# A change to a kernel

A Trainium2 kernel in raw Bass. Each change is traced through the code before it is run; then its result is given, and at the end why.

## The inputs

From the reference program:

~~~python
D_MODEL = 1024
BATCH = 1
SEQ = 256
DEPTH = 2
N_MIXERS = 4
GROUP_WIDTH = D_MODEL // N_MIXERS
HEAD_DIM = 64
N_GROUP_HEADS = GROUP_WIDTH // HEAD_DIM
D_FF = 4 * D_MODEL
N_MOD = 6
RMS_EPS = 1e-6
NEG_INF = -1e30
ROPE_THETA = 500000.0
ROPE_DIM = HEAD_DIM // 4
CONV_WIDTH = 3
CMP_BLOCK = 32
CMP_STRIDE = 16
CMP_HIDDEN = 2 * HEAD_DIM
SLC_BLOCK = 64
N_SLC = 16
N_INIT_BLOCKS = 1
N_LOCAL_BLOCKS = 2
FORCE_BONUS = 1e4
WINDOW = 512
Q_BLOCK = 128
N_BRANCH = 3
GLA_DK = HEAD_DIM // 2
GLA_DV = HEAD_DIM
GLA_RANK = 16
GLA_TAU = 16.0
GLA_CHUNK = 64
GMLP_CHUNK = 128
GMLP_DIM = GROUP_WIDTH // N_GROUP_HEADS
SPLIT_SIZES = (
    GROUP_WIDTH, GROUP_WIDTH, GROUP_WIDTH,
    GROUP_WIDTH, 2 * N_BRANCH * HEAD_DIM, N_BRANCH * N_GROUP_HEADS,
    N_GROUP_HEADS * GLA_DK, N_GROUP_HEADS * GLA_DK,
    N_GROUP_HEADS * GLA_DV, N_GROUP_HEADS * GLA_DV, GLA_RANK,
    GROUP_WIDTH, GROUP_WIDTH,
)
D_IN_PROJ = sum(SPLIT_SIZES)
N_EVEN = (DEPTH + 1) // 2
N_ODD = DEPTH // 2
def setup_inputs(seed=0):
    out = dict(first_inputs(seed))
    for name, value in second_inputs(seed + 1).items():
        if name != "x":
            out[name + "_2"] = value
    return out
def setup_inputs(seed=0):
    import zlib
    import numpy as np
    out = dict(_drawn_inputs(seed))
    spreads = {}
    factors = {'cmp_pos': 3.625,
     'gdn_a_log_2': 4.105,
     'gdn_dt_bias_2': 3.112,
     'gdn_norm_2': 6.528,
     'sb_q_norm_2': 8.0,
     'sb_k_norm_2': 8.0}
    for name, (base, spread) in spreads.items():
        noise = np.random.default_rng([zlib.crc32(name.encode()), seed]).standard_normal(out[name].shape)
        drawn = base * np.exp(spread * noise) if base else spread * noise
        out[name] = __import__('jax').numpy.asarray(drawn.astype(out[name].dtype))
    for name, factor in factors.items():
        out[name] = (out[name] * factor).astype(out[name].dtype)
    return out
~~~

## The kernel

This version passes the check below. Parts that the changes do not touch are left out, as marked.

~~~python
from contextlib import ExitStack
import numpy as np
from concourse import mybir
F32 = mybir.dt.float32
F32R = mybir.dt.float32r
I32 = mybir.dt.int32
ALU = mybir.AluOpType
ACT = mybir.ActivationFunctionType
AX = mybir.AxisListType
P = 128
SEQ = 256
D = 1024
KD = D // P
# ... lines 14 to 24 left out
LHS_AT, TEMP_AT, SPLIT_AT = 8200, 10248, 12304
# ... lines 26 to 31 left out
UNITS = ((0, 1), (2, 3), (4, 5), (6,), (7,))
# ... lines 33 to 61 left out
    l, at = q // 6, q % 6 * D
    name, i = ("w_mod", l) if l < 2 else ("ada_w_2", l - 2)
    return [("features", name, i, at + 2 * P * kk) for kk in range(KD // 2)]
def mods_beside(name):
# ... lines 66 to 70 left out
    if kind == "mixed" and l == 0:
# ... lines 72 to 85 left out
def plan():
    phases = [(("start", 0), [("mod", s) for q in mods_beside(("start", 0)) for s in mod_slots(q)])]
    for l, kind in enumerate(LAYERS):
# ... lines 89 to 94 left out
        if kind == "mix":
            first, others = merge(outs[:1], ("mixed", l)), [("gemm", s) for s in outs[1:3]]
            phases.append((("mixed", l), first + [("mod", s) for q in mods_beside(("mixed", l)) for s in mod_slots(q)] + others))
# ... lines 98 to 102 left out
def pack_stream(inputs):
    slots = [s for _, items in plan() for _, s in items]
    out = np.zeros((len(slots), P, SLOT), np.float32)
    for n, s in enumerate(slots):
# ... lines 107 to 151 left out
    where, at = {}, 0
# ... lines 153 to 165 left out
        after = x["norm_g"][l, 1::2].reshape(2, KD, P) if l < 2 else np.ones((2, KD, P), np.float32)
# ... lines 167 to 187 left out
class Signal:
    def __init__(self, sem):
        self.sem, self.base, self.made = sem, 0, 0
    def one(self):
        self.made += 1
        return self.sem, 1
    def dma(self):
        self.made += 16
        return self.sem, 16
    def at(self, n):
        return self.sem, self.base + n
# ... lines 199 to 201 left out
def build(nc, stream, small, const, rows, x_in, pos_in, out, SM, CT):
    with ExitStack() as ctx:
# ... lines 204 to 237 left out
        asp = nc.alloc_sbuf_tensor_at("acts_hi_lo", [P, 2, 2, 2, SEQ], F32R, offset=base + 4 * LHS_AT)
# ... lines 239 to 267 left out
        rows_no = {n: a for a, n in enumerate(rows_slots)}
        state = {"issued": 0, "consumed": 0, "split": 0}
        items_of = dict(phases)
        def phase_slots(name):
            n0, items = state["consumed"] - state["split"], items_of[name]
            state["consumed"] = n0 + len(items)
            state["split"] = 0
            return list(range(n0, n0 + len(items)))
        def slots_to_split():
            n0 = state["consumed"]
            state["split"] = PRE
            state["consumed"] += PRE
            return list(range(n0, n0 + PRE))
        def load_weights(sp):
            while state["issued"] < len(flat) and state["issued"] - RING < state["consumed"]:
                n = state["issued"]
# ... lines 284 to 287 left out
                state["issued"] += 1
# ... lines 289 to 300 left out
        acts_hi, acts_lo = sig("acts_hi_ready"), sig("acts_lo_ready")
# ... lines 302 to 318 left out
        def split_hi(act, n):
            wait_slot(act, n)
            g = product_no[n]
            for half, at, released, ready in ((0, 0, half_multiplied, half_hi_ready), (1, HALF, multiplied, hi_ready)):
                if g >= 2:
                    act.wait_ge(released.sem, g - 1)
                act.activation(wsp[:, g % 2, 0, at:at + HALF], ring[:, n % RING, at:at + HALF], ACT.Copy).then_inc(*ready.one())
        def split_lo(dve, n):
            g = product_no[n]
            for half, at, ready, done in ((0, 0, half_hi_ready, (half_lo_ready.sem, 1)), (1, HALF, hi_ready, (used["dve"], 1))):
                dve.wait_ge(ready.sem, g + 1)
                dve.tensor_tensor(wsp[:, g % 2, 1, at:at + HALF], ring[:, n % RING, at:at + HALF],
                                  wsp[:, g % 2, 0, at:at + HALF].bitcast(F32), ALU.subtract).then_inc(*done)
        def mod_sums(dve, order, n, q, kk):
            wait_slot(dve, n)
            if q == 12 and kk == 0:
                dve.wait_ge(sig("cond2_ready").sem, 1)
# ... lines 336 to 356 left out
        def slots_of(name):
            n0, items = phase_slots(name)[0], items_of[name]
            mod, todo, seen = mods_beside(name), [], 0
            state["cmp"] = [n0 + d for d, (what, _) in enumerate(items) if what == "cmp"]
# ... lines 361 to 369 left out
        def gemm_phase(blk, name, token_major, evac, pairs=None, split_next=None, beside=None, banks=4, split_weights=False):
# ... lines 371 to 378 left out
            h_hi, h_lo = state["h_hi"], state["h_lo"]
# ... lines 380 to 387 left out
            following = slots_to_split() if split_weights or split_next is not None else []
# ... lines 389 to 395 left out
            def _(pe):
                work = pe_beside and pe_beside(pe)
                for i, n in enumerate(gemm):
# ... lines 399 to 401 left out
                    for k in range(KD):
                        if k == 0:
                            pe.wait_ge(half_lo_ready.sem, product_no[n] + 1)
# ... lines 405 to 423 left out
            def _(act):
                def take(i):
                    if pairs and i % 2:
                        return
                    act.wait_ge(multiplied.sem, first_product + i + 1)
                    evac(act, i, PS[:, i % banks, :]).then_inc(*taken.one())
                work = act_beside and act_beside(act)
                for i, n in enumerate(gemm):
                    if i >= PRE:
                        split_hi(act, n)
# ... lines 434 to 438 left out
                for n in following:
                    split_hi(act, n)
# ... lines 441 to 443 left out
            def _(pool):
# ... lines 445 to 447 left out
                if split_next is not None:
                    pool.wait_ge(*bank_taken(2 * PRE - 1 if pairs else PRE - 1))
                    split_acts(pool, split_next, following)
            @blk.vector
            def _(dve):
                order = Order(dve, "dve_order")
                work = dve_beside and dve_beside(dve, order)
                def pair(i):
                    if pairs and i % 2:
                        dve.wait_ge(multiplied.sem, first_product + i + 1)
# ... lines 458 to 460 left out
                for what, n, q, kk in todo:
# ... lines 462 to 464 left out
                    if i >= PRE:
                        split_lo(dve, n)
# ... lines 467 to 471 left out
                for n in following:
                    split_lo(dve, n)
                pair(n_pe - 1)
                rest(work)
            state["taken"] = [bank_taken(i) for i in range(n_pe)]
# ... lines 477 to 490 left out
        def norm_of(l, half, updated):
# ... lines 492 to 497 left out
            state["h_hi"] = [hd.at(k + 1) for k in range(KD)]
            state["h_lo"] = [ld.at(k + 1) for k in range(KD)]
# ... lines 500 to 520 left out
            def dve_scale(dve):
                dve.wait_ge(*rx.at(1))
                for k in range(KD + 1):
# ... lines 524 to 526 left out
                    if k:
                        dve.wait_ge(*hd.at(k))
                        dve.scalar_tensor_tensor(lo[:, k - 1, :], tmp[:, (k - 1) % 4, :], mods[:, q, k - 1:k],
                                                 hi[:, k - 1, :].bitcast(F32), ALU.add, ALU.subtract).then_inc(*ld.one())
            return pe_part, (act_root, act_scale), (dve_root, dve_scale)
        def start_phase(blk):
            _, todo = slots_of(("start", 0))
            following = slots_to_split()
# ... lines 535 to 543 left out
            def _(act):
# ... lines 545 to 552 left out
                for u, tiles in enumerate(UNITS):
                    k0, k1 = tiles[0], tiles[-1] + 1
                    act.wait_ge(*tr.at(k0 // 2 + 1))
                    act.activation(X[:, k0:k1, :], PS[:, k0 // 2, k0 % 2 * SEQ:k0 % 2 * SEQ + (k1 - k0) * SEQ].rearrange(
                        "p (k t) -> p k t", t=SEQ), ACT.Copy).then_inc(*xt.one())
                norm[1][0](act)
                for n in following:
                    split_hi(act, n)
# ... lines 561 to 573 left out
            def _(dve):
# ... lines 575 to 579 left out
                for q, (quarter, dst) in enumerate(((0.25, 2), (0.0, 3))):
# ... lines 581 to 590 left out
                    last = dve.tensor_scalar(rot[:, dst, :, :], a, -3.1415925, None, ALU.max)
                    if q == 0:
                        order(last)
                    else:
                        last.then_inc(*angles.one())
# ... lines 596 to 601 left out
                for n in following:
                    split_lo(dve, n)
                norm[2][1](dve)
            close()
        def split_acts(pool, lhs, slots, before=0, ready=None):
            for i, n in list(enumerate(slots))[before:]:
                a = rows_no[n]
                for g, released in enumerate((half_multiplied, multiplied)):
                    if ready:
                        pool.wait_ge(*ready[2 * i + g])
                    if a >= 2:
                        pool.wait_ge(released.sem, product_no[rows_slots[a - 2]] + 1)
                    src = lhs[:, 2 * i + g, :]
                    pool.tensor_copy(asp[:, a % 2, 0, g, :], src).then_inc(*acts_hi.one())
                    pool.wait_ge(acts_hi.sem, 2 * a + g + 1)
                    pool.tensor_tensor(asp[:, a % 2, 1, g, :], src, asp[:, a % 2, 0, g, :].bitcast(F32),
                                       ALU.subtract).then_inc(*acts_lo.one())
        def rows_half(pe, n, g, y_of, fresh):
            w_hi, w_lo = halves_of(n, "rows")
            a = rows_no[n]
            a_hi, a_lo = asp[:, a % 2, 0, :, :], asp[:, a % 2, 1, :, :]
            pe.wait_ge(acts_lo.sem, 2 * a + g + 1)
            if g:
                pe.wait_ge(used["dve"], ordinal[n][1])
            else:
                pe.wait_ge(half_lo_ready.sem, product_no[n] + 1)
            for k in range(KD):
                for j, (w, x) in enumerate(pieces(w_hi, w_lo, a_hi, a_lo)):
                    mm = pe.matmul(y_of(k), w[:, g, k * P:(k + 1) * P], x[:, g, :],
                                   start=fresh and g + j == 0 and (k % 2 == 0 or k == KD - 1), stop=False, skip_group_check=True)
            mm.then_inc(*(multiplied if g else half_multiplied).one())
        def rows_gemm_phase(blk, name, l, lhs, half, acts_split=0, acts_ready=None, next_norm=None, fresh=True):
            split_before = state["split"]
            slots, todo = slots_of(name)
# ... lines 636 to 639 left out
            following = slots_to_split() if next_norm else []
# ... lines 641 to 643 left out
            last, n_units = len(slots) - 1, len(UNITS)
            unit_ends = {tiles[-1]: u for u, tiles in enumerate(UNITS)}
            def y_of(k, n=1):
# ... lines 647 to 649 left out
            before = state.pop("taken", None)
# ... lines 651 to 654 left out
            def _(pool):
                split_acts(pool, lhs, slots, acts_split, acts_ready)
            @blk.tensor
            def _(pe):
                for i, n in enumerate(slots):
                    w_hi, w_lo = halves_of(n, "rows")
                    a = rows_no[n]
                    pe.wait_ge(acts_lo.sem, 2 * a + (2 if i == last else 1))
                    a_hi, a_lo = asp[:, a % 2, 0, :, :], asp[:, a % 2, 1, :, :]
                    pe.wait_ge(half_lo_ready.sem, product_no[n] + 1)
                    if i == last:
                        pe.wait_ge(used["dve"], ordinal[n][1])
                    for g, k in sorted(((g, k) for g in range(2) for k in range(KD)), key=lambda o: o[::-1] if i == last else o):
# ... lines 668 to 670 left out
                        if i < last and g == 1 and k == 0:
                            mm.then_inc(*half_multiplied.one())
                            pe.wait_ge(used["dve"], ordinal[n][1])
                            pe.wait_ge(acts_lo.sem, 2 * a + 2)
                        for j, (w, x) in enumerate(pieces(w_hi, w_lo, a_hi, a_lo)):
                            mm = pe.matmul(y_of(k), w[:, g, k * P:(k + 1) * P], x[:, g, :],
                                           start=fresh and i + g + j == 0 and (k % 2 == 0 or k == KD - 1),
                                           stop=i == last and g == 1 and j == 2, skip_group_check=True)
                        if i == last and g == 0 and k == KD - 1:
                            mm.then_inc(*half_multiplied.one())
                        if i == last and g == 1 and k in unit_ends:
# ... lines 682 to 691 left out
            def wait_unit(eng, u):
                if u < n_units - 1:
                    eng.wait_ge(*bd.at(u + 1))
                else:
                    eng.wait_ge(multiplied.sem, product_no[slots[-1]] + 1)
            @blk.scalar
            def _(act):
                for n in slots[split_before:] + following:
                    split_hi(act, n)
                if normed:
                    for u, tiles in enumerate(UNITS):
# ... lines 703 to 705 left out
                        act.activation(sq[:, u % 2, 0:len(tiles) * SEQ], y_of(tiles[0], len(tiles)), ACT.Square).then_inc(*ysq.one())
                        for k in tiles:
                            ins = act.activation(z[:, k, :], y_of(k), ACT.Copy, scale=mods[:, gate, k:k + 1])
# ... lines 709 to 714 left out
            def _(dve):
                order = Order(dve, "dve_order")
                i = 0
                for what, n, q, kk in todo:
# ... lines 719 to 721 left out
                    if i >= split_before:
                        split_lo(dve, n)
                    i += 1
                for n in following:
                    split_lo(dve, n)
# ... lines 727 to 730 left out
                for u, tiles in enumerate(UNITS):
# ... lines 732 to 740 left out
                    for k in tiles:
                        ins = dve.scalar_tensor_tensor(X[:, k, :], y_of(k), mods[:, gate, k:k + 1], X[:, k, :], ALU.mult, ALU.add)
# ... lines 743 to 745 left out
            state["x_ready"] = [xu.at(u + 1) for u, tiles in enumerate(UNITS) for _ in tiles]
            close()
        def ffn_phases(blk, l):
            U = area(0, FF1 // P, SEQ) if l < 2 else area(0, FF2 // P, SEQ)
            tmp = area(TEMP_AT, 2, 512)
            if l < 2:
# ... lines 752 to 758 left out
                acts_ready = [t for t in state["taken"] for _ in range(2)]
            else:
                swiglu_phase(blk, l, U, tmp)
                acts_ready = [t for t in state["taken"][1::2] for _ in range(2)]
            rows_gemm_phase(blk, ("down", l), l, U, 1, acts_split=PRE, acts_ready=acts_ready,
# ... lines 764 to 779 left out
        def mix_layer(l):
# ... lines 781 to 784 left out
            oT = area(5920, KD, SEQ)
            def evac(act, i, bank):
                halves = bank.rearrange("p (g c) -> p g c", g=2)
                if i == 0:
                    act.activation(lrT[0:16, :], bank[0:16, 256:512], ACT.Copy).then_inc(*sig("lr_copied").one())
                    act.wait_ge(*sig("lr_copied").at(1))
                    return act.activation(lkT, bank[:, 0:256], ACT.Copy)
                if i == 1:
                    return act.activation(area(1536, 2, SEQ), halves, ACT.Copy)
                if i in CONV:
                    at = CONV[i]
                    return act.activation(convT[:, at:at + 2, :], halves, ACT.Copy)
                dst = {4: QK[:, :, 0:256], 5: QK[:, :, 256:512], 11: VN[:, :, 0:140], 6: MU, 2: MV, 3: LV, 7: LG}[i]
                return act.activation(dst, halves[:, :, 0:dst.shape[2]], ACT.Silu if i == 7 else ACT.Copy)
# ... lines 799 to 801 left out
            def proj(blk):
                nsa_pe, nsa_act, blocks, rotation = nsa_inputs(l, kvcT, QK, VN)
                pe, act, dve, pool = short_mixers(l, convT, lqT, lkT, lrT, LV, LG, MU, MV, oT, blocks, rotation)
                gemm_phase(blk, ("proj", l), token_major, evac, banks=3, split_weights=True,
                           beside=(side_by_side(pe, nsa_pe), side_by_side(act, nsa_act), dve, pool))
            return proj, lambda blk: nsa_out_phase(blk, l, VN, oT), oT[:, 2:4, :]
# ... lines 808 to 828 left out
        def nsa_inputs(l, kvcT, QK, VN):
# ... lines 830 to 837 left out
            state["nsa"] = {"kv": kv_sb.at(2), "turned": qtk.at(3), "gate": gd.at(1)}
# ... lines 839 to 848 left out
            def rotation(pool, order):
                pool.wait_ge(*taken.at(6))
                order(pool.tensor_copy(QKR, QK))
                for m in range(TT):
# ... lines 853 to 856 left out
                    for sign, a, b2, o in ((ALU.subtract, 0, 8, 0), (ALU.add, 8, 0, 8)):
# ... lines 858 to 864 left out
            def pe_beside(pe):
                cmp_slots = state["cmp"]
# ... lines 867 to 902 left out
            def act_beside(act):
                for i in range(12):
                    if i == 8:
                        act.wait_ge(used["pe"], ordinal[state["cmp"][1]][1])
                        act.activation(hid[0:32, :], PS[0:32, 3, 0:P], ACT.Silu).then_inc(*hid_sb.one())
                        act.wait_ge(*qt.at(1))
                        act.activation(qT, PS[:, 4, :].rearrange("p (k t) -> p k t", k=2), ACT.Copy).then_inc(*qtk.one())
                    if i == 9:
                        act.wait_ge(*ht.at(1))
                        act.activation(hidT, PS[:, 3, P:P + 32].rearrange("p (j n) -> p j n", j=2), ACT.Copy).then_inc(*hid_sb.one())
                    if i == 10:
                        act.wait_ge(*kv_ps.at(1))
                        act.activation(kcT[:, 0:CMP_N], PS[:, 3, 160:160 + CMP_N], ACT.Copy).then_inc(*kv_sb.one())
                        act.activation(vc[0:CMP_N, :], PS[0:CMP_N, 3, 192:256], ACT.Copy).then_inc(*kv_sb.one())
                    if i == 11:
                        for j, bank, dst in ((0, 4, qrT), (1, 3, krT)):
                            act.wait_ge(*qt.at(j + 2))
                            act.activation(dst, PS[:, bank, :].rearrange("p (k t) -> p k t", k=2), ACT.Copy).then_inc(*qtk.one())
# ... lines 921 to 925 left out
        def short_mixers(l, convT, lqT, lkT, lrT, LV, LG, MU, MV, oT, blocks, rotation):
            S = 8192
# ... lines 928 to 937 left out
            on = area(S + 2560, TT, 256)
# ... lines 939 to 954 left out
            state["shorts_mixed"] = {"banks": done.at(2), 2: done.at(2), 3: done.at(1), 0: done.at(3)}
            def pool_beside(pool):
                order = Order(pool, "pool_order")
                pool.memset(qz, 0.0).then_inc(*zz.one())
                if l == 0:
                    pool.wait_ge(sig("layer0_inputs").sem, 32)
# ... lines 961 to 972 left out
            def dve_beside(dve, order):
                for _ in range(3):
                    yield
                if l == 0:
                    dve.wait_ge(sig("layer0_inputs").sem, 32)
# ... lines 978 to 986 left out
                order(dve.tensor_tensor(d4, c4, c4[:, :, 32:33].broadcast_to((P, 4, 64)), ALU.subtract))
                dve.tensor_tensor(w_.rearrange("p (n t) -> p n t", n=4), c4,
                                  c4[:, :, 63:64].broadcast_to((P, 4, 64)), ALU.subtract).then_inc(*dd.one())
# ... lines 990 to 993 left out
                dve.tensor_tensor(df, V8, bc(stat[:, 8:16], HD), ALU.subtract).then_inc(*dfr.one())
# ... lines 995 to 1034 left out
                on8 = on.rearrange("p m (h v) -> p (m h) v", v=HD)
                order(dve.tensor_tensor(on8, PS[:, 7, :].rearrange("p (a v) -> p a v", v=HD), bc(stat[:, 0:8], HD), ALU.mult))
                dve.wait_ge(*taken.at(8))
                dve.tensor_tensor(on, on, LG, ALU.mult).then_inc(*onr.one())
                yield
                dve.wait_ge(*ft.at(1))
                dve.tensor_copy(oT[:, 6:8, :], PS[:, 6, :].rearrange("p (k t) -> p k t", k=2)).then_inc(*done.one())
                dve.wait_ge(*ft.at(2))
                dve.tensor_copy(oT[:, 4:6, :], PS[:, 5, :].rearrange("p (k t) -> p k t", k=2)).then_inc(*done.one())
                yield
                dve.wait_ge(*taken.at(11))
                z, y = convT[:, 4:6, :], oT[:, 0:2, :]
# ... lines 1047 to 1055 left out
            def act_beside(act):
# ... lines 1057 to 1072 left out
                for m in range(TT):
                    act.wait_ge(*ap_.at(m + 1))
                    act.activation(att[:, m, :, :], PS[:, 6 + m, :].rearrange("p (h t) -> p h t", h=4),
                                   ACT.Copy).then_inc(*at_.one())
# ... lines 1077 to 1083 left out
            def pe_beside(pe):
# ... lines 1085 to 1087 left out
                if l == 0:
                    pe.wait_ge(sig("layer0_inputs").sem, 32)
# ... lines 1090 to 1129 left out
                pe.wait_ge(*onr.at(1))
                transposes(pe, lambda i: g[:, i % 2, i // 2 * P:i // 2 * P + P], 4, 6, ft)
                pe.wait_ge(*onr.at(2))
                transposes(pe, lambda i: on[:, i % 2, i // 2 * P:i // 2 * P + P], 4, 5, ft)
            return pe_beside, act_beside, dve_beside, pool_beside
        def nsa_out_phase(blk, l, VN, oT):
            slots, todo = slots_of(("mixed", l))
            following = slots_to_split()
            v = nsa_views()
            kcT, vc, gate, wgt, mx, sm, sc, mxc, rsc = (v[n] for n in ("kcT", "vc", "gate", "wgt", "mx", "sm", "sc", "mxc", "rsc"))
            qT, qrT, krT = v["qT"], v["qrT"], v["krT"]
            S1 = heads[:, 0:2048].rearrange("p (b e k t) -> p b e k t", b=2, e=2, k=2)
            S0 = heads[:, 2048:3072].rearrange("p (b e k t) -> p b e k t", b=2, e=2, k=2)
            pTs = [unloaded(1536, 4, P), unloaded(2048, 4, P), unloaded(2688, 4, P), unloaded(3200, 4, P),
                   heads[:, 3072:3584].rearrange("p (a k) -> p a k", a=4), heads[:, 3584:4096].rearrange("p (a k) -> p a k", a=4)]
            pcT, O, tmp = area(3872, 8, P), area(4896, TT, 256), area(5408, TT, 256)
            sq, gr = area(TEMP_AT, 4, 2, SEQ), stat[:, 64:72]
            groups = (2, 3, 0, 1)
            scale = HD ** -0.5
            ready, taken = state.pop("nsa"), state.pop("taken")
            mixed = state.pop("shorts_mixed")
            cs, sd, ex, pc, pct, pcs, oc = (sig(n) for n in (
                "cmp_scores", "cmp_shifted", "cmp_exp", "cmp_probs", "cmp_probs_T", "cmp_probs_T_taken", "cmp_out"))
            ws, wt, mxd, pe_, ptp, pta, ptd, ob = (sig(n) for n in (
                "scores_in_psum", "scores_taken", "row_max", "probs_ready", "probs_T_in_psum", "probs_T_taken_act", "probs_T_taken", "attn_out"))
            fin, ft, nt = sig("outputs_ready"), sig("outputs_turned"), sig("nsa_mixed")
            gsq, gsum, grt, grc, gsp, on = (sig(n) for n in (
                "y_squares", "y_square_sums", "y_roots", "y_rstd", "y_rstd_spread", "group_normed"))
            blocks = [(b, m, h, kt) for b in range(2) for m in range(TT) for h in range(4) for kt in range(m + 1)]
            turn = (1, 2, 0, 4, 5, 3)
            by_act = (1, 2, 4, 5, 3)
# ... lines 1161 to 1166 stand in the diff
            def turned_taken(eng, q):
                if q in by_act:
                    eng.wait_ge(*pta.at(by_act.index(q) + 1))
                else:
                    eng.wait_ge(*ptd.at(1))
            @blk.sync
            def _(sp):
                load_weights(sp)
            @blk.tensor
            def _(pe):
                def scores(r):
                    b, m, e = rounds[r]
                    bank, width = score_bank[r], (m + 1) * P
                    if r >= 5:
                        pe.wait_ge(*wt.at(r - 3))
                    for k2 in range(2):
                        mm = pe.matmul(PS[:, bank, k2 * width:(k2 + 1) * width], qrT[64 * e:64 * e + 64, k2, m * P:(m + 1) * P],
                                       krT[64 * e:64 * e + 64, b, 0:width], start=True, stop=True)
                    mm.then_inc(*ws.one())
                def turn_probs(q):
                    for i in range(4):
                        b, m, h, kt = blocks[4 * q + i]
                        pe.wait_ge(*pe_.at(prob_no[b, m, h] + 1))
                        src = (S1 if m else S0)[:, b, h % 2, h // 2, kt * P:(kt + 1) * P]
                        mm = pe.transpose(PS[:, bank_of[q], i * P:(i + 1) * P], src, ident)
                    mm.then_inc(*ptp.one())
                def turn_cmp(j, bank):
                    for a in range(4):
                        mm = pe.transpose(PS[0:CMP_N, bank, a * P:a * P + P], sc[:, 4 * j + a, 0:CMP_N], ident)
                    mm.then_inc(*pct.one())
                def attend(b, bank):
# ... lines 1198 to 1202 left out
                def sums(i, bank, col, first):
                    pe.wait_ge(*gsq.at(i + 1))
                    for c in range(2):
                        for m in range(TT):
                            mm = pe.matmul(PS[:, bank, col + m:col + m + 1], sq[:, i, c, m * P:(m + 1) * P], ones[:, 0:1],
                                           start=first and c + m == 0, stop=c == 1, skip_group_check=True)
                    return mm
# ... lines 1210 to 1220 left out
                pe.wait_ge(*mixed["banks"])
# ... lines 1222 to 1230 left out
                for i in range(3):
                    mm = sums(i, 2, 2 * i, i == 0)
                mm.then_inc(*gsum.one())
# ... lines 1234 to 1242 left out
                for g in range(2):
                    rows_half(pe, slots[0], g, y_of, fresh=True)
                turned_taken(pe, 1)
                turn_probs(0)
                turned_taken(pe, 2)
                pe.wait_ge(*pc.at(1))
                turn_cmp(0, 0)
                pe.wait_ge(*on.at(4))
                spread_group(2, 2, 0, True)
                turned_taken(pe, 0)
                turn_cmp(1, 3)
                pe.wait_ge(*pcs.at(1))
                turn_probs(4)
                pe.wait_ge(*pcs.at(2))
                turn_probs(5)
                turned_taken(pe, 4)
                turn_probs(3)
                turned_taken(pe, 5)
                for m in range(TT):
                    for h in range(4):
                        a = 4 * (h % 2) + 2 * m + h // 2
                        mm = pe.matmul(PS[:, 3, (4 * m + h) * HD:(4 * m + h + 1) * HD], pcT[0:CMP_N, a, :], vc[0:CMP_N, :],
                                       start=True, stop=True)
                mm.then_inc(*oc.one())
                turned_taken(pe, 3)
                pe.wait_ge(*ready["gate"])
                attend(0, 0)
                pe.wait_ge(*on.at(6))
                attend(1, 2)
                rows_half(pe, slots[1], 0, y_of, fresh=False)
# ... lines 1273 to 1283 stand in the diff
                    g = groups[i]
                    act.activation(sq[:, i, :, :], oT[:, 2 * g:2 * g + 2, :], ACT.Square).then_inc(*gsq.one())
                def exponentials(b, m):
                    act.wait_ge(*mxd.at(2 * b + 2 - m))
                    for h in range(4):
                        e, k2 = h % 2, h // 2
                        s = (S1 if m else S0)[:, b, e, k2, :]
                        i = 8 * b + 4 * m + 2 * e + k2
                        act.activation(s, s, ACT.Exp, bias=mx[:, i:i + 1], accum_out=sm[:, i:i + 1]).then_inc(*pe_.one())
                def take_probs(q):
                    act.wait_ge(*ptp.at(turn.index(q) + 1))
                    act.activation(pTs[q], PS[:, bank_of[q], :].rearrange("p (a k) -> p a k", a=4), ACT.Copy).then_inc(*pta.one())
                for i in range(3):
                    act.wait_ge(*mixed[groups[i]])
                    squares(i)
                act.wait_ge(*gsum.at(1))
                act.activation(gr[:, 0:6], PS[:, 2, 0:6], ACT.Sqrt, bias=cst("eps"), scale=1.0 / 256).then_inc(*grt.one())
                exponentials(0, 1)
                exponentials(0, 0)
                take_probs(1)
                take_probs(2)
                act.wait_ge(*sd.at(1))
                act.activation(sc[:, :, 0:CMP_N], sc[:, :, 0:CMP_N], ACT.Exp).then_inc(*ex.one())
                exponentials(1, 1)
                exponentials(1, 0)
                for q in (4, 5, 3):
                    take_probs(q)
                split_hi(act, slots[1])
# ... lines 1312 to 1321 stand in the diff
                    g = groups[i]
                    split_acts(pool, oT[:, 2 * g:2 * g + 2, :], slots[i:i + 1], ready=[on.at(2 * i + 1), on.at(2 * i + 2)])
            @blk.vector
            def _(dve):
                order = Order(dve, "dve_order")
                def scores_masked(r):
                    b, m, e = rounds[r]
                    width = (m + 1) * P
                    mask = cst("nsa_add")[:, 256 - width:256].unsqueeze(1).broadcast_to((P, 2, width))
                    dve.wait_ge(*ws.at(r + 1))
                    dve.scalar_tensor_tensor((S1 if m else S0)[:, b, e, :, :],
                                             PS[:, score_bank[r], 0:2 * width].rearrange("p (h k) -> p h k", h=2),
                                             scale, mask, ALU.mult, ALU.add).then_inc(*wt.one())
                def row_max(b, m):
                    dve.wait_ge(*wt.at(4 * b + 4 - 2 * m))
                    i = 8 * b + 4 * m
                    dve.tensor_reduce(mx[:, i:i + 4], (S1 if m else S0)[:, b, :, :, :].rearrange("p e h k -> p (e h) k"),
                                      AX.X, ALU.max, negate=True).then_inc(*mxd.one())
                def normed(i, bank, at):
                    g = groups[i]
                    dve.wait_ge(*gsp.at(max(i + 1, 2)))
                    for k in (2 * g, 2 * g + 1):
                        dve.scalar_tensor_tensor(oT[:, k, :], oT[:, k, :], prm(f"ogain{l}")[:, k:k + 1],
                                                 PS[:, bank, at:at + SEQ], ALU.mult, ALU.mult).then_inc(*on.one())
                def four_blocks(b):
                    return cst(b).rearrange("p (a n) -> p a n", a=4)[:, :, 0:CMP_N]
                dve.wait_ge(multiplied.sem, product_no[slots[0]])
                scores_masked(0)
                scores_masked(1)
                row_max(0, 1)
# ... lines 1352 to 1361 left out
                dve.tensor_tensor(scv, scv, bc(mxc, CMP_N), ALU.subtract).then_inc(*sd.one())
# ... lines 1363 to 1390 left out
                    if what == "mod":
                        mod_sums(dve, order, n, q, kk)
                dve.wait_ge(*ready["gate"])
                dve.wait_ge(*pe_.at(16))
                order(dve.reciprocal(sm, sm))
                gv = gate.rearrange("p m (h b) -> p b m h", b=3)
                for br in range(3):
                    src = (rsc if br == 0 else sm[:, 8 * (br - 1):8 * br])
                    if br == 0:
                        src = src.rearrange("p (e m k) -> p m k e", e=2, m=2)
                    else:
                        src = src.rearrange("p (m e k) -> p m k e", e=2, m=2)
                    for m in range(TT):
                        order(dve.tensor_tensor(wgt[:, br, 4 * m:4 * m + 4].rearrange("p (k e) -> p k e", e=2),
                                                gv[:, br, m, :].rearrange("p (k e) -> p k e", e=2),
                                                src[:, m, :, :], ALU.mult))
                split_lo(dve, slots[1])
                O8, t8 = (a.rearrange("p m (h d) -> p (m h) d", d=HD) for a in (O, tmp))
                for br, bank, done in ((0, 3, oc.at(1)), (1, 0, ob.at(1)), (2, 2, ob.at(2))):
                    src = PS[:, bank, :].rearrange("p (a d) -> p a d", d=HD)
                    dve.wait_ge(*done)
                    if br == 0:
                        order(dve.tensor_tensor(O8, src, bc(wgt[:, 0, :], HD), ALU.mult))
                    else:
                        order(dve.tensor_tensor(t8, src, bc(wgt[:, br, :], HD), ALU.mult))
                        ins = dve.tensor_tensor(O8, O8, t8, ALU.add)
                        if br == 1:
                            order(ins)
                        else:
                            ins.then_inc(*fin.one())
# ... lines 1421 to 1432 stand in the diff
            Q = area(0, 12, SEQ)
            AB = area(3072, TT, 8)
            oT = area(3088, KD, SEQ)
            GT = area(5136, TT, 512)
            SQ = area(6160, TT, 1536)
            S = 9232
            def evac(act, i, bank):
                halves = bank.rearrange("p (g c) -> p g c", g=2)
                if i == 0:
                    return act.activation(AB, halves[:, :, 0:8], ACT.Copy)
                if i < 7:
                    return act.activation(Q[:, 2 * i - 2:2 * i, :], halves, ACT.Copy)
                if 11 <= i < 13:
                    return act.activation(GT[:, :, (i - 11) * 256:(i - 10) * 256], halves, ACT.Silu)
                s = i - 7 if i < 11 else i - 9
                return act.activation(SQ[:, :, s * 256:(s + 1) * 256], halves, ACT.Copy)
            def proj(blk):
                gemm_phase(blk, ("proj", l), lambda i: 8 if i == 0 else (0 if i < 7 else 256), evac, beside=delta_inputs(Q, AB, SQ))
            def mixers():
                hyb_mixers(Q, GT, SQ, oT, S)
            return proj, mixers, oT
        ST = {n: 64 + 8 * i for i, n in enumerate(("g", "beta", "gc", "glast", "eg", "ed", "beg", "t0", "t1"))}
        def st8(name):
            return stat[:, ST[name]:ST[name] + 8]
        def delta_inputs(Q, AB, SQ):
            Y = spare[:, 0:1536].rearrange("p (s c t) -> p s c t", s=3, c=2)
            sq = area(9232, 8, SEQ)
            head_sq = area(11280, 2, 512)
            hsq, hrd, hgo, hrt = sig("heads_squared"), sig("heads_summed"), sig("heads_mean"), sig("heads_root")
            w = prm("hyb_conv")
# ... lines 1463 to 1468 left out
            def act_beside(act):
# ... lines 1470 to 1473 left out
                act.wait_ge(sig("layer2_inputs").sem, 32)
                for i in range(15):
# ... lines 1476 to 1486 left out
                    if 1 <= j <= 6:
# ... lines 1488 to 1490 left out
                        for c in range(2):
                            ch = 2 * j - 2 + c
                            act.activation(Y[:, j % 3, c, :], Q[:, ch, :], ACT.Copy,
# ... lines 1494 to 1519 left out
            def dve_beside(dve, order):
                dve.wait_ge(sig("layer2_inputs").sem, 32)
# ... lines 1522 to 1577 left out
        def hyb_mixers(Q, GT, SQ, oT, S):
# ... lines 1579 to 1622 left out
            with block() as blk:
# ... lines 1624 to 1750 left out
                def _(dve):
# ... lines 1752 to 1760 left out
                    def exponents(h0):
                        for h in (h0, h0 + 1):
                            dve.wait_ge(*rp.at(h + 1))
                            dve.tensor_tensor(Z(h), Z(h), PS[:, 6 + h % 2, 0:384], ALU.subtract).then_inc(*dif.one())
                    dve.wait_ge(*gcp.at(1))
                    order(dve.tensor_copy(stat[:, ST["gc"]:ST["gc"] + 16], PS[:, 7, 0:16]))
                    dve.tensor_tensor(st8("t0"), st8("glast"), st8("gc"), ALU.subtract).then_inc(*gcs.one())
                    dve.wait_ge(*gbp.at(1))
                    dve.wait_ge(*tr.at(4))
                    for i in range(8):
                        dve.scalar_tensor_tensor(decT[:, i, :], square(0, i), col("gc", i),
                                                 cst("gdn_add"), ALU.subtract, ALU.add).then_inc(*dcs.one())
# ... lines 1773 to 1794 left out
                    for g in range(2):
                        h = slice(4 * g, 4 * g + 4)
                        dve.tensor_tensor(T_[:, h, :], eye, four(g), ALU.subtract).then_inc(*tup.one())
                        dve.tensor_tensor(U_[:, h, :], eye, CT[0][:, h, :], ALU.subtract).then_inc(*uup.one())
                    for v in range(1, 6):
                        for g in range(2):
                            h = slice(4 * g, 4 * g + 4)
                            if v < 5:
                                dve.wait_ge(*twp.at(2 * (v - 1) + g + 1))
                                dve.wait_ge(*tup.at(2 * (v - 1) + g + 1))
                                dve.tensor_tensor(T_[:, h, :], T_[:, h, :], four(4 + g), ALU.subtract).then_inc(*tup.one())
                            dve.wait_ge(*wup.at(2 * (v - 1) + g + 1))
                            dve.wait_ge(*uup.at(2 * (v - 1) + g + 1))
                            dve.tensor_tensor(U_[:, h, :], U_[:, h, :], four(g), ALU.subtract).then_inc(*uup.one())
# ... lines 1809 to 1818 left out
                    for n in range(4):
# ... lines 1820 to 1823 left out
                        else:
                            dve.wait_ge(*vps.at(n))
                            dve.tensor_tensor(v4[rows, :, m, :], u4[rows, :, m, :],
                                              PS[rows, 0, :].rearrange("p (h t) -> p h t", h=4), ALU.subtract).then_inc(*vns.one())
# ... lines 1828 to 1844 left out
                    for b in range(2):
                        dve.wait_ge(*ft.at(b + 1))
                        order(dve.tensor_copy(oT[:, 2 * b:2 * b + 2, :], PS[:, 4 + b, :].rearrange("p (k t) -> p k t", k=2)))
# ... lines 1848 to 1865 left out
                def _(act):
# ... lines 1867 to 1869 left out
                    for b in (0, 2):
                        act.wait_ge(*tr.at(b + 1))
                        act.activation(qkT[:, 2 * b:2 * b + 2, :], PS[:, 2 + b, :].rearrange("p (k t) -> p k t", k=2),
                                       ACT.Copy, scale=gain[:, b // 2:b // 2 + 1]).then_inc(*tka.one())
# ... lines 1874 to 1881 left out
                    for v in range(1, 6):
                        for g in range(2):
                            act.wait_ge(*wps.at(2 * (v - 1) + g + 1))
                            act.activation(W_[:, 4 * g:4 * g + 4, :], four(2 + g), ACT.Copy).then_inc(*wsb.one())
# ... lines 1886 to 1890 left out
                    act.activation(u, bank2(2), ACT.Copy).then_inc(*us.one())
# ... lines 1892 to 1894 left out
                    for b in range(2):
                        act.wait_ge(*op.at(b + 1))
                        act.activation(oT[:, 4 + 2 * b:6 + 2 * b, :], PS[:, 2 + b, :].rearrange("p (k t) -> p k t", k=2),
                                       ACT.Copy).then_inc(*tka.one())
# ... lines 1899 to 1902 left out
        def ret_layer(l):
            QK = area(0, 16, SEQ)
            V, G = area(4096, TT, 2048), area(8192, TT, 2048)
            oT = area(0, 16, SEQ)
            def evac(act, i, bank):
                halves = bank.rearrange("p (g c) -> p g c", g=2)
                if i < 8:
                    return act.activation(QK[:, 2 * i:2 * i + 2, :], halves, ACT.Copy, scale=1.0 if i < 4 else 256 ** -0.5)
                if i < 16:
                    return act.activation(V[:, :, (i - 8) * 256:(i - 7) * 256], halves, ACT.Copy)
# ... lines 1913 to 1915 left out
            return proj, lambda: ret_phase(QK, V, G, oT), oT
        def rotations(QK):
# ... lines 1918 to 1920 left out
            def pool_beside(pool):
                order = Order(pool, "pool_order")
                for h in range(8):
# ... lines 1924 to 1928 left out
                    order(pool.tensor_tensor(x1, t[0], t[1], ALU.subtract))
# ... lines 1930 to 1932 left out
        def ret_phase(QK, V, G, oT):
# ... lines 1934 to 1940 left out
            with block() as blk:
# ... lines 1942 to 1945 left out
                def _(dve):
# ... lines 1947 to 1959 left out
                    for b in range(1, 8, 2):
                        dve.wait_ge(*ft.at(b + 1))
                        dve.tensor_copy(oT[:, 2 * b:2 * b + 2, :],
                                        PS[:, b, :].rearrange("p (k t) -> p k t", k=2)).then_inc(*fd.one())
                @blk.scalar
                def _(act):
# ... lines 1966 to 1972 left out
                    for b in range(0, 8, 2):
                        act.wait_ge(*ft.at(b + 1))
                        act.activation(oT[:, 2 * b:2 * b + 2, :], PS[:, b, :].rearrange("p (k t) -> p k t", k=2),
                                       ACT.Copy).then_inc(*fa.one())
# ... lines 1977 to 1994 left out
        def final_phase(blk):
            tr, cp = sig("outputs_turned"), sig("outputs_copied")
            y = area(0, TT, D)
            x_ready = state["x_ready"]
# ... lines 1999 to 2007 left out
            def _(act):
                for c in range(2):
                    act.wait_ge(*tr.at(2 * c + 1))
                    act.activation(y[:, 0, c * 512:(c + 1) * 512], PS[:, 3 * c, :], ACT.Copy).then_inc(*sig("copied_act").one())
# ... lines 2012 to 2017 left out
                    dve.wait_ge(*tr.at(2 * c + 2))
                    dve.tensor_copy(y[:, 1, c * 512:(c + 1) * 512], PS[:, 2 + 2 * c, :]).then_inc(*cp.one())
            @blk.sync
            def _(sp):
                for c in range(2):
                    sp.wait_ge(*cp.at(c + 1))
                    sp.dma_start(out[:, 1:2, c * 512:(c + 1) * 512], y[:, 1:2, c * 512:(c + 1) * 512]).then_inc(
                        *sig("output_stored").dma())
                sp.wait_ge(*sig("output_stored").at(64))
            close()
        def later_inputs(blk):
            @blk.sync
            def _(sp):
                sp.wait_ge(*state.pop("attended"))
                sp.dma_start(smallS[:, late_small:], small[:, late_small:]).then_inc(*sig("layer2_inputs").dma())
                sp.dma_start(constS[:, late_const:], const[:, late_const:]).then_inc(*sig("layer2_inputs").dma())
        def second_condition(blk):
            @blk.sync
            def _(sp):
                sp.dma_start(cond[:, 1, :], rows[:, D:2 * D]).then_inc(*sig("cond2_loaded").dma())
            @blk.scalar
            def _(act):
                act.wait_ge(sig("cond2_loaded").sem, 16)
                act.activation(cond[:, 1, :], cond[:, 1, :], ACT.Silu).then_inc(*sig("cond2_ready").one())
        layers = [{"mix": mix_layer, "hyb": hyb_layer, "ret": ret_layer}[kind](l) for l, kind in enumerate(LAYERS)]
        def outputs(blk, l, mixed, **how):
            rows_gemm_phase(blk, ("out", l), l, mixed, 0, next_norm=(l, 1), **how)
        with block() as blk:
            start_phase(blk)
            for l in range(2):
# ... lines 2048 to 2054 stand in the diff
                if l == 0:
                    second_condition(blk)
            layers[2][0](blk)
            @blk.sync
            def _(sp):
                sp.wait_ge(sig("layer2_inputs").sem, 32)
        for l in range(2, len(LAYERS)):
            _, mixers, mixed = layers[l]
            mixers()
            with block() as blk:
                outputs(blk, l, mixed)
                ffn_phases(blk, l)
                if l + 1 < len(LAYERS):
                    layers[l + 1][0](blk)
                else:
                    final_phase(blk)
def kernel(**inputs):
    import numpy as _np
    import concourse.bacc as _bacc
    from concourse.bass_utils import run_bass_kernel_spmd as _run
    x = {k: _np.asarray(v) for k, v in inputs.items()}
    sm_at, small = pack_columns(small_params(x))
    ct_at, const = pack_columns(const_tables())
    arrays = {
        "stream": pack_stream(x), "small": small, "const": const, "rows": _np.ascontiguousarray(row_params(x)),
        "x": _np.ascontiguousarray(x["x"].reshape(TT, P, D).transpose(1, 0, 2)),
        "pos": _np.ascontiguousarray(x["positions"].reshape(TT, P).T),
    }
    nc = _bacc.Bacc("TRN2", target_bir_lowering=False, num_devices=1)
    aps = {n: nc.dram_tensor(f"in_{n}_dram", a.shape, mybir.dt.from_np(a.dtype), kind="ExternalInput").ap()
# ... lines 2085 to 2090 left out
~~~

## The check

Each version is built for the chip and then run in the instruction-level simulator with its race detector on. The run must end, and the outputs must be finite and agree with the reference within bounds. A version can fail by a data race, a semaphore race, a deadlock, NaN or inf, wrong values, a read of memory that it has not written, or a refusal by the build. The simulator fills memory that was never written with NaN and refuses most reads of bytes that still belong to an earlier tile.

## Change 1, to the kernel above

~~~diff
--- before.py
+++ after.py
@@ -1161,6 +1161,7 @@
             bank_of = {1: 3, 2: 0, 0: 3, 4: 0, 5: 3, 3: 0}
             rounds = [(b, m, e) for b in range(2) for m in (1, 0) for e in range(2)]
             score_bank = (3, 4, 5, 6, 7, 4, 5, 6)
+            last = rows_no[following[0]]
             prob_no = {(b, m, h): 8 * b + 4 * (1 - m) + h for b in range(2) for m in range(TT) for h in range(4)}
             def y_of(k):
                 return PS[:, 1, 0:SEQ] if k == KD - 1 else PS[:, 4 + k // 2, k % 2 * SEQ:(k % 2 + 1) * SEQ]
@@ -1273,11 +1274,11 @@
                 pe.wait_ge(*fin.at(1))
                 transposes(pe, lambda i: O[:, i % 2, i // 2 * P:i // 2 * P + P], 4, 3, ft)
                 rows_half(pe, slots[1], 1, y_of, fresh=False)
+                sums(3, 0, 0, True).then_inc(*gsum.one())
                 rows_half(pe, slots[2], 0, y_of, fresh=False)
-                sums(3, 0, 0, True).then_inc(*gsum.one())
-                rows_half(pe, slots[2], 1, y_of, fresh=False)
                 pe.wait_ge(*grc.at(2))
                 spread_group(3, 2, 0, True)
+                rows_half(pe, slots[2], 1, y_of, fresh=False)
             @blk.scalar
             def _(act):
                 def squares(i):
@@ -1312,10 +1313,14 @@
                 split_hi(act, slots[2])
                 act.wait_ge(*nt.at(1))
                 squares(3)
+                for n in following:
+                    split_hi(act, n)
                 act.wait_ge(*gsum.at(2))
                 act.activation(gr[:, 6:8], PS[:, 0, 0:2], ACT.Sqrt, bias=cst("eps"), scale=1.0 / 256).then_inc(*grt.one())
-                for n in following:
-                    split_hi(act, n)
+                act.wait_ge(acts_lo.sem, 2 * last)
+                for g in range(2):
+                    act.wait_ge(*on.at(7 + g))
+                    act.activation(asp[:, last % 2, 0, g, :], oT[:, 2 + g, :], ACT.Copy).then_inc(*acts_hi.one())
             @blk.gpsimd
             def _(pool):
                 for i in range(3):
@@ -1421,12 +1426,16 @@
                 split_lo(dve, slots[2])
                 dve.wait_ge(*ft.at(1))
                 dve.tensor_copy(oT[:, 2:4, :], PS[:, 3, :].rearrange("p (k t) -> p k t", k=2)).then_inc(*nt.one())
+                for n in following:
+                    split_lo(dve, n)
                 dve.wait_ge(*grt.at(2))
                 dve.reciprocal(gr[:, 6:8], gr[:, 6:8]).then_inc(*grc.one())
-                for n in following:
-                    split_lo(dve, n)
                 normed(3, 2, 0)
-            state["mixed"] = [on.at(7), on.at(8)]
+                dve.wait_ge(acts_lo.sem, 2 * last)
+                for g in range(2):
+                    dve.wait_ge(acts_hi.sem, 2 * last + g + 1)
+                    dve.tensor_tensor(asp[:, last % 2, 1, g, :], oT[:, 2 + g, :], asp[:, last % 2, 0, g, :].bitcast(F32),
+                                      ALU.subtract).then_inc(*acts_lo.one())
             state["attended"] = ob.at(2)
             close()
         def hyb_layer(l):
@@ -2048,7 +2057,7 @@
                 inputs, mixers, mixed = layers[l]
                 inputs(blk)
                 mixers(blk)
-                outputs(blk, l, mixed, acts_ready=state.pop("mixed"), fresh=False)
+                outputs(blk, l, mixed, acts_split=1, fresh=False)
                 if l == 1:
                     later_inputs(blk)
                 ffn_phases(blk, l)
~~~

### Trace

1. Hunks in order.
 - Hunk 1: adds `last = rows_no[following[0]]`.
 - Hunk 2, PE: `sums(3, 0, 0, True)` (bank 0, `gsum`) moves before `rows_half(slots[2], 0)`. `rows_half(slots[2], 1)` moves after the `grc` wait and `spread_group(3, 2, 0, True)` (bank 2).
 - Hunk 3, ACT: `split_hi` of `following` moves before the `gsum` wait. ACT then waits on `acts_lo` and `on`, and writes the hi half of `asp[:, last % 2]`, incrementing `acts_hi` twice.
 - Hunk 4, DVE: `split_lo` of `following` moves before the `grt` wait. After `normed(3, 2, 0)`, DVE writes the lo half of `asp` and increments `acts_lo` twice. `state["mixed"]` goes.
 - Hunk 5: `outputs(...)` gets `acts_split=1` in place of `acts_ready`.

2. How many slots are in `following`, and in phase ("out", l)? The number matters: a second slot in `following` would wait in `split_hi` for `multiplied` of `slots[2]`, whose second half now stands behind `grc`, and `grc` stands behind that split. The definition of `PRE` is left out. The old `state["mixed"]` had two entries, indexed as `ready[2 * i + g]` from i = 0, so the out phase had exactly one rows slot. With `PRE` = 2, `slots_to_split` would claim two slots, `phase_slots` would step back by two and forward by one gemm slot, and the second would be split again by the next `following`. The printed bookkeeping therefore fits `PRE` = 1. There is one following slot, the fourth 256-row slice. The plan agrees: `outs[:1]` and `outs[1:3]` lie in the mixed phase.

3. The index `last`. Rows numbers run `slots[0]` = last-3, `slots[1]` = last-2, `slots[2]` = last-1, following = last. Taking last = 3, Pool makes `acts_hi` and `acts_lo` reach 2, 4 and 6. ACT waits for `acts_lo` ≥ 6, then makes `acts_hi` 7 and 8. DVE makes `acts_lo` 7 and 8. The out phase waits for `2 * a + 2` = 8, its `i == last` case. The inner `last` there is another function's local. Counts agree.

4. Can increments from different engines meet one wait? ACT increments `acts_hi` only after `acts_lo` ≥ 6, and each Pool lo follows its own hi wait, so all six Pool `acts_hi` increments are in. DVE increments `acts_lo` only after 6 as well. PE's wait of 6 for `rows_half(slots[2], 1)` is met by Pool alone. The next Pool increments come in the up projection's `split_acts` or later, after `bank_taken`. That follows PE products issued after the out slot, and PE had waited for `acts_lo` ≥ 8. The new increments are therefore ordered before Pool's next ones.

5. Is `asp[:, last % 2]` free when ACT writes it? Its last user was `slots[1]` (last-2). `split_acts` guarded this with `pool.wait_ge(released.sem, ...)`, and the new code has no such line. ACT waits for `gsum.at(2)`, which `sums(3, ...)` raises. In the new PE order that matmul follows `rows_half(pe, slots[1], 1, ...)`. The Trainium skill's TensorE page states that MATMULs start and complete in program order, so both halves of `slots[1]` have been read. Pool's own accesses to that buffer are covered by `acts_lo` ≥ 6. DVE's lo write waits for `acts_hi` ≥ 7, raised by ACT after that same wait. The replacement is sound.

6. Are source bytes ready? `normed(3, 2, 0)` has `groups[3]` = 1 and writes `oT[:, 2]` and `oT[:, 3]`, raising `on` to 7 and 8. ACT waits for `on.at(7 + g)` and reads `oT[:, 2 + g]`. DVE reads the same row after `acts_hi`, which carries ACT's wait on `on`, so DVE's own read-after-write also passes through a semaphore. The skill warns that DVE's DRAIN gives no such safety; here the semaphore does.

7. Could the engines wait in a ring? PE: turning O (`ft`), `slots[1]` half 1, then `sums(3)` waits for `gsq.at(4)`. ACT reaches `squares(3)` after `split_hi(slots[2])`, which needs only `slots[0]` multiplied, and `nt.at(1)`. DVE gives `nt` after `split_lo(slots[2])` and `ft.at(1)`, both available. ACT then splits `following`: with product number g it waits for `half_multiplied` and `multiplied` ≥ g-1, which ends at `slots[1]`. That is finished before `sums`. DVE's `split_lo` follows. `gsum(2)` lets ACT do the Sqrt, `grt(2)` lets DVE do the reciprocal, and `grc(2)` lets PE spread. PE's half 0 of `slots[2]` between them needs `acts_lo` ≥ 5 and `half_lo_ready`, both made earlier. DVE then norms, ACT splits hi, DVE splits lo. `acts_lo` ≥ 6 depends on Pool with `on` 5 and 6 and `slots[0]` only. Nothing closes into a cycle.

8. Does the earlier weight split stall on the ring? `load_weights` issues up to `consumed`, which includes `following`. The release waits are in lines left out, but the earlier product slots have passed `split_lo`, the mod sums stand before in DVE order, and the cmp slots belong to the projection phase. No printed line ties their release to `slots[2]`'s second half.

9. PSUM. `sums(3, 0, 0, True)` overwrites bank 0, last read by DVE for branch 1 before `fin`; PE waits for `fin.at(1)`. ACT reads bank 0 after `gsum(2)`, while PE writes only `y_of` banks 4 to 7 and 1. `spread_group` uses bank 2, whose branch 2 read also precedes `fin`. DVE reads bank 2 in `normed` while the moved `rows_half` writes banks 4 to 7 and 1, so no bank is shared. A start in bank 0 or 2 clears only that bank's bits, and the running y sums stay intact. The body of `spread_group` is left out.

10. Operands. ACT Copy into F32R SBUF from SBUF matches `split_hi`'s form. The DVE subtract has `[P, SEQ]` operands and bitcasts hi to F32 as Pool did. Both SBUF inputs start at partition 0. hi plus lo still restores the activation, whichever engine rounds.

11. Out phase. `list(enumerate(slots))[1:]` is empty for one slot, so Pool splits nothing and `ready=None` is never indexed. PE reads `asp[:, a % 2]` after `acts_lo` = 7 and 8. Later writes that might reuse `oT` come from consumers of that product, so they follow both reads. The only printed `state.pop("mixed")` is removed with its writer. DVE lines left out could bind their own `last`; nothing printed does so in this phase.

12. Weighing. No fault follows from the printed lines. The riskiest access is ACT's hi write into the buffer of `slots[1]`, without a direct release wait. It is closed by `act.wait_ge(*gsum.at(2))` with `sums(3, ...)` behind `rows_half(pe, slots[1], 1, ...)`. The remaining doubt is the unseen `PRE`, which the one-slot out phase makes 1. The forecast is that the version passes.

Verdict before the run: it passes the check (chance of passing: 88 in 100).

### Result

The version passed the check. It also gave the right result on a Trainium2 chip.

## Why change 1 passed

A near version failed with a semaphore race:

~~~text
SemaphoreRace: Activation (I-1821) increments semaphore 113:acts_hi_ready from 6 to 7 and is not ordered after Pool (I-1851)'s wait for it >= 6, which can be met by Pool (I-1849) (incremented it to 6) and also by this update: on hardware the wait may pass after either.
~~~

From that version to this one:

~~~diff
--- before.py
+++ after.py
@@ -1318,4 +1318,5 @@
                 act.wait_ge(*gsum.at(2))
                 act.activation(gr[:, 6:8], PS[:, 0, 0:2], ACT.Sqrt, bias=cst("eps"), scale=1.0 / 256).then_inc(*grt.one())
+                act.wait_ge(acts_lo.sem, 2 * last)
                 for g in range(2):
                     act.wait_ge(*on.at(7 + g))
~~~

ACT now raises `acts_hi`, a semaphore that Pool alone raised in this phase. For `slots[2]`, Pool copies each half, waits with `pool.wait_ge(acts_hi.sem, 2 * a + g + 1)` and only then subtracts. With a = 2, g = 1 the wait is for 6. ACT's first new increment takes the count from 6 to 7. A count cannot say who raised it, so ACT's increment must come after Pool's wait, or at least after the Pool increment to 6 that is meant to meet it.

`act.wait_ge(acts_lo.sem, 2 * last)` ensures this. With `last` = 3 it waits for 6, and Pool's sixth `acts_lo` increment sits on the subtract behind the very wait for `acts_hi` >= 6. The near version lacks only this line, and its message names that pair: Activation's 6 to 7 against Pool's wait >= 6. ACT's other waits do not help there: `gsum.at(2)` and `on.at(7)` are reached through `sums(3, 0, 0, True)` and `spread_group`, and `rows_half(pe, slots[2], 1, ...)`, the one product needing `acts_lo` >= 6, now stands after them. DVE's wait comes too late, since it orders only DVE's own increments. The rule is the message's, applied to the code.

Reuse of the buffer of `slots[1]` is covered apart from this, by `gsum.at(2)` and matmuls completing in program order, as the TensorE page states.

The trace in hindsight. The forecast was right. Step 4 decided it: `acts_lo` >= 6 before ACT's increments, with "each Pool lo follows its own hi wait", is exactly the chain that the near version lacks. The message's 6 to 7 also confirms step 3's `last` = 3. Step 8 misstates one bound: the condition `state["issued"] - RING < state["consumed"]` lets `load_weights` issue up to `RING` slots past `consumed`, not only up to it. Its use of the bound, that the slots of `following` are issued, still holds. Step 12 ranked reuse of the `slots[1]` buffer as the riskiest access, while the near version's run exposed the shared `acts_hi` count that step 4 had closed. Step 2 inferred `PRE` = 1 from the old two-entry `state["mixed"]`; steps 4, 8 and 9 leaned in part on left-out lines (the next Pool increments, ring release, the body of `spread_group`). The pass settles these doubts for the checker, and the chip gave the right result as well.

To carry over. When part of a producer's work moves to another engine that raises the same semaphore, check, for every earlier wait on that count, that the new engine's first increment is ordered after the wait or after the old producer's increments that meet it. The old producer's wait on its own increments counts too. A completion raised behind that last wait, as `acts_lo` is here, gives the order.
